# A change to a kernel

A Trainium2 kernel in Tile. Each change is traced through the code before it is run; then its result is given, and at the end why.

## The inputs

From the reference program:

~~~python
D_MODEL = 1024
BATCH = 1
SEQ = 1024
DEPTH = 1
HEAD_DIM = 64
MIX_WIDTH = D_MODEL
ATTN_WIDTH = MIX_WIDTH // 2
FOURIER_WIDTH = MIX_WIDTH - ATTN_WIDTH
N_FOURIER_GROUPS = FOURIER_WIDTH // HEAD_DIM
N_Q_HEADS = ATTN_WIDTH // HEAD_DIM
Q_PER_KV = 4
N_KV_HEADS = N_Q_HEADS // Q_PER_KV
KV_WIDTH = N_KV_HEADS * HEAD_DIM
IN_PROJ_WIDTH = FOURIER_WIDTH + ATTN_WIDTH + 2 * KV_WIDTH
WINDOW = 128
BLOCK = 128
N_BUCKETS = 32
MAX_DISTANCE = 128
N_EXPERTS = 16
CAPACITY_FACTOR = 2
D_EXPERT = 1024
N_ADA = 6
EPS = 1e-6
kernel_name = "hybrid_fourier_window_gqa_ec_moe_block"
_drawn_inputs = setup_inputs
def setup_inputs(seed: int = 0) -> dict:
    key = jax.random.key(seed)
    ks = jax.random.split(key, 18)
    f32 = jnp.float32
    nrm = lambda k, shape, s: jax.random.normal(k, shape, f32) * s
    L, D = DEPTH, D_MODEL
    return {
        "x": nrm(ks[0], (BATCH, SEQ, D), 1.0),
        "c": nrm(ks[1], (BATCH, D), 1.0),
        "rel_bias": nrm(ks[2], (N_BUCKETS, N_Q_HEADS), 0.5),
        "w_ada": nrm(ks[3], (L, D, N_ADA * D), 0.5 * D ** -0.5),
        "b_ada": nrm(ks[4], (L, N_ADA * D), 0.02),
        "norm_mix_g": 1.0 + nrm(ks[5], (L, D), 0.02),
        "norm_ffn_g": 1.0 + nrm(ks[6], (L, D), 0.02),
        "w_in": nrm(ks[7], (L, D, IN_PROJ_WIDTH), D ** -0.5),
        "w_fourier": nrm(ks[8], (L, N_FOURIER_GROUPS, HEAD_DIM, HEAD_DIM), HEAD_DIM ** -0.5),
        "b_fourier": nrm(ks[9], (L, N_FOURIER_GROUPS, HEAD_DIM), 0.02),
        "q_norm_g": 1.0 + nrm(ks[10], (L, HEAD_DIM), 0.02),
        "k_norm_g": 1.0 + nrm(ks[11], (L, HEAD_DIM), 0.02),
        "sink": nrm(ks[12], (L, N_Q_HEADS), 1.0),
        "w_out": nrm(ks[13], (L, MIX_WIDTH, D), MIX_WIDTH ** -0.5),
        "w_router": nrm(ks[14], (L, D, N_EXPERTS), D ** -0.5),
        "w_gate": nrm(ks[15], (L, N_EXPERTS, D, D_EXPERT), D ** -0.5),
        "w_up": nrm(ks[16], (L, N_EXPERTS, D, D_EXPERT), D ** -0.5),
        "w_down": nrm(ks[17], (L, N_EXPERTS, D_EXPERT, D), D_EXPERT ** -0.5),
    }
def setup_inputs(seed=0):
    import zlib
    import numpy as np
    out = dict(_drawn_inputs(seed))
    spreads = {}
    factors = {'rel_bias': 4.848,
     'b_ada': 3.583,
     'norm_mix_g': 8.0,
     'norm_ffn_g': 8.0,
     'b_fourier': 8.0,
     'q_norm_g': 8.0,
     'k_norm_g': 8.0,
     'sink': 8.0}
    for name, (base, spread) in spreads.items():
        noise = np.random.default_rng([zlib.crc32(name.encode()), seed]).standard_normal(out[name].shape)
        drawn = base * np.exp(spread * noise) if base else spread * noise
        out[name] = __import__('jax').numpy.asarray(drawn.astype(out[name].dtype))
    for name, factor in factors.items():
        out[name] = (out[name] * factor).astype(out[name].dtype)
    return out
~~~

## The kernel

This version passes the check below. Parts that the changes do not touch are left out, as marked.

~~~python
import itertools
import math
from contextlib import ExitStack
import numpy as np
import concourse.bass as bass
import concourse.tile as tile
from concourse import mybir
from concourse._compat import with_exitstack
F32 = mybir.dt.float32
F32R = mybir.dt.float32r
BF = mybir.dt.bfloat16
I32 = mybir.dt.int32
AF = mybir.ActivationFunctionType
OP = mybir.AluOpType
AX = mybir.AxisListType
D = 1024
S = 1024
NT = 8
KC = 8
HD = 64
NH = 8
NE = 16
CAP = 128
EPS = 1e-6
NEG = -1.0e30
NOSYNC = mybir.DependencyInfo(mybir.DependencyClass.NoSync, mybir.DependencyReason.DATA)
PINNED = ("PE", "DVE", "Activation", "Pool", "SP")
RAW1, RAW2, RAW3 = 4, 5, 4
SCRATCH = 4096
WLO = (0, 768, 768, 1280, 768, 1280, 768, 768)
VR, SB, PB, WB, YB = 3, 9, 2, 4, 3
OLD = NT - 2
NSW, RATE0, RATE1, RATE2 = 5, 3.0, 2.0, 1.3
TK = 3
EARLY, LATER, HELD = (0, 1, 2, 3, 9, 10), (13, 14, 4, 5, 6, 7, 8), 11
@with_exitstack
def block_kernel(ctx: ExitStack, tc: tile.TileContext, t_in, out):
    nc = tc.nc
    PE, ACT, DVE, POOL, SP = nc.tensor, nc.scalar, nc.vector, nc.gpsimd, nc.sync
    x = t_in["x"][0]
    w_ada, b_ada = t_in["w_ada"][0], t_in["b_ada"]
    w_in, w_out = t_in["w_in"][0], t_in["w_out"][0]
    w_gate, w_up, w_down = t_in["w_gate"][0], t_in["w_up"][0], t_in["w_down"][0]
    out2 = out[0]
    def pool(name, bufs=1, space=None, **kw):
        if space is None:
            return tc.tile_pool(name=name, bufs=bufs, reuse_waits="tile", **kw)
        return tc.tile_pool(name=name, bufs=bufs, space=space, **kw)
    cst = ctx.enter_context(pool("cst"))
    dram = ctx.enter_context(pool("dram", space=bass.MemoryType.DRAM))
    ps = ctx.enter_context(pool("ps", bufs=2, space=bass.MemoryType.PSUM))
    raw1 = ctx.enter_context(pool("raw1", bufs=RAW1))
    def pt(name="pt"):
        return ps.tile([128, 512], F32, name=name, tag="pt", bufs=2)
    def banks(stack, name, **tags):
        p = stack.enter_context(pool(name, space=bass.MemoryType.PSUM))
        return [lambda t=t, n=n: p.tile([128, 512], F32, name=t, tag=t, bufs=n) for t, n in tags.items()]
    def mm3(o, lh, ll, rh, rl, start, stop):
        PE.matmul(o, lh, rh, start=start, stop=False)
        PE.matmul(o, ll, rh, start=False, stop=False)
        return PE.matmul(o, lh, rl, start=False, stop=stop)
    def split(hi, lo, src, eng=None):
        ACT.activation(hi, src, AF.Copy)
        return (eng or DVE).tensor_tensor(lo, src, hi.bitcast(F32), op=OP.subtract)
    def raw(shape):
        return raw1.tile(shape, F32, name="raw", tag="raw")
    ident = cst.tile([128, 128], F32, name="ident")
    c_t = cst.tile([128, 8], F32, name="c_t")
    c_act = cst.tile([128, 8], F32, name="c_act")
    cols = cst.tile([128, 4, 8], F32, name="cols")
    bshc, bscc, ng1c, bfc = (cols[:, i, :] for i in range(4))
    ones = cst.tile([128, 256], F32, name="ones")
    mhalf = cst.tile([128, 16], F32, name="mhalf")
    G1c = cst.tile([128, 8], F32, name="G1c")
    sh1c = cst.tile([128, 8], F32, name="sh1c")
    aff = cst.tile([128, NT, NE], F32, name="aff")
    bestw = cst.tile([128, 32], F32, name="best")
    best = bestw[:, :NE]
    bestT = cst.tile([16, 128], F32, name="bestT")
    SP.dma_start(c_t, t_in["c"].rearrange("b (p j) -> (b p) j", j=8))
    ACT.activation(c_act, c_t, AF.Silu)
    POOL.memset(ones, 1.0)
    POOL.memset(mhalf, -0.5)
    md = dram.tile([4, D], F32, name="md")
    ydf = dram.tile([NT, 128, 4, 128], F32, name="ydf")
    yda = [dram.tile([128, 4, 128], F32, name=f"yda{t}") for t in range(NT)]
    h2d = dram.tile([S, D], F32, name="h2d")
    def mac(acc, u, n, j0):
        for j in range(n):
            w = c_act[:, j0 + j:j0 + j + 1]
            if j0 + j == 0:
                DVE.tensor_scalar(acc, u[:, j, :], w, None, op0=OP.mult)
            else:
                DVE.scalar_tensor_tensor(acc, u[:, j, :], w, acc, op0=OP.mult, op1=OP.add)
    def traced():
        return len(nc.cur_bb.bb.instructions)
    def in_order(start, *engines):
        last = {}
        for i in list(nc.cur_bb.bb.instructions)[start:]:
            e = str(i.engine).split(".")[-1]
            if e in engines:
                if e in last:
                    tc.add_manual_dep(i, last[e].name, NOSYNC, reason="program order")
                last[e] = i
    def drain(g):
        for _ in g:
            pass
    def ada_row(acc, br, px, part, cc):
        col = part * 1024 + cc * 512
        for jh in range(2):
            u = raw([128, 4, 512])
            SP.dma_start(u, w_ada_v[:, jh * 4:jh * 4 + 4, col:col + 512])
            for j in (0, 2):
                mac(acc, u[:, j:j + 2], 2, jh * 4 + j)
                yield
        SP.dma_start(br, b_ada[:, col:col + 512])
        yield
        p = px()
        PE.matmul(p[0:1], ones[:, 0:1], acc, start=True, stop=True)
        DVE.tensor_tensor(br, p[0:1], br, op=OP.add)
        SP.dma_start(md[part - 2:part - 1, cc * 512:cc * 512 + 512], br)
    w_ada_v = w_ada.rearrange("(p j) c -> p j c", j=8)
    w_in_v = w_in.rearrange("(k p) c -> p k c", p=128)
    def rms(pool_, src, name, tag, bufs, eng=None):
        junk = pool_.tile([128, D], BF, name="junk", tag=tag, bufs=bufs)
        ss = pool_.tile([128, 1], F32, name=name + "s", bufs=3)
        ACT.activation(junk, src, AF.Square, accum_out=ss)
        (eng or DVE).tensor_scalar(ss, ss, 1.0 / D, EPS, op0=OP.mult, op1=OP.add)
        rs = pool_.tile([128, 1], F32, name=name + "r", bufs=3)
        POOL.tensor_tensor(rs, ss, mhalf[:, 0:1], op=OP.pow)
        return rs
    p_at, p_u, p_a, p_w, p_f, p_b, p_c = (ExitStack() for _ in range(7))
    at = p_at.enter_context(pool("at", side="right"))
    at0 = p_at.enter_context(pool("at0", side="right"))
    ust = p_u.enter_context(pool("ust", side="right"))
    pu, pv, px = banks(p_a, "psA", pu=4, pv=1, px=1)
    p1 = p_a.enter_context(pool("p1"))
    qn = [at0.tile([128, 512], F32, name=f"qn{t}") for t in range(2)]
    gg = at0.tile([128, 64], F32, name="gg")
    khi = at.tile([128, 2, S], F32R, name="khi")
    klo = at.tile([128, 2, S], F32R, name="klo")
    vf = at.tile([128, NT, 128], F32, name="vf")
    qn += [at.tile([128, 512], F32, name=f"qn{t}") for t in range(2, NT)]
    u_n = [ust.tile([128, 512], F32, name=f"un{t}") for t in range(4)]
    u_hi = ust.tile([128, 4, 512], F32, name="u_hi")
    u_n += [u_hi[:, t, :] for t in range(4)]
    xs = {}
    def stage():
        return p1.tile([128, 1280], F32, name="ws", bufs=2)
    def load_x(t):
        xs[t] = p1.tile([128, D], F32, name="xt", bufs=4)
        SP.dma_start(xs[t], x[t * 128:(t + 1) * 128, :])
    def norm_x(t):
        rs = rms(p1, xs[t], "x", tag="hf", bufs=2)
        ACT.activation(xs[t], xs[t], AF.Copy, scale=rs)
    halves = [((0,), 0, 8), ((1,), 0, 8)] + [((k, k + 1), j, 4) for k in (2, 4, 6) for j in (0, 4)]
    def load_mod(h):
        ks, j, n = halves[h]
        w = len(ks) * 128
        u = raw([128, n, 2, w])
        for i, part in enumerate((1, 0)):
            c0 = part * 1024 + ks[0] * 128
            SP.dma_start(u[:, :, i, :], w_ada_v[:, j:j + n, c0:c0 + w])
        mods[h] = u.rearrange("p j a c -> p j (a c)")
    def mod_mac(h):
        ks, j, n = halves[h]
        if j == 0:
            maccs[ks] = qn[4 + (0, 1, 2, 0, 3, 0, 0)[ks[0]]][:, :len(ks) * 256]
        mac(maccs[ks], mods.pop(h), n, j)
    def mod_sum(*ks):
        acc = maccs.pop(ks)
        mp = pt()
        for i in range(2 * len(ks)):
            PE.matmul(mp[:, 2 * i:2 * i + 2], acc[:, i * 128:i * 128 + 128], ones[:, 0:2], start=True, stop=True)
        msums[ks] = mp
    def mod_cols(*ks):
        mp = msums.pop(ks)
        n = len(ks)
        c = slice(ks[0], ks[0] + n)
        DVE.tensor_tensor(G1c[:, c], mp[:, 0:2 * n:2], bscc[:, c], op=OP.add)
        DVE.tensor_tensor(G1c[:, c], G1c[:, c], ng1c[:, c], op=OP.mult)
        DVE.tensor_tensor(sh1c[:, c], mp[:, 2 * n:4 * n:2], bshc[:, c], op=OP.add)
    def chunk(ts, kc0, nk):
        tp = pt()
        w = len(ts) * 128
        n = nk * w
        for a in range(nk):
            for s_, t in enumerate(ts):
                PE.transpose(tp[:, a * w + s_ * 128:a * w + s_ * 128 + 128],
                             xs[t][:, (kc0 + a) * 128:(kc0 + a + 1) * 128], ident)
        hf = p1.tile([128, 512], F32, name="hf", bufs=2)
        hi = p1.tile([128, 512], F32R, name="hh", bufs=3)
        lo = p1.tile([128, 512], F32R, name="hl", bufs=3)
        for a in range(nk):
            kc = kc0 + a
            ACT.activation(hf[:, a * w:a * w + w], tp[:, a * w:a * w + w], AF.Identity, scale=G1c[:, kc:kc + 1],
                           bias=sh1c[:, kc:kc + 1])
        split(hi[:, :n], lo[:, :n], hf[:, :n], POOL)
        return hi, lo
    px_ = [px]
    def qknorm(t, kk):
        q_n = qn[t]
        ACT.activation(sq[:, 512:], kk, AF.Square)
        ACT.activation(sq[:, :512], q_n, AF.Square)
        qs = ust.tile([128, 10], F32, name="qs", bufs=2)
        DVE.tensor_reduce(qs, sq.rearrange("p (h d) -> p h d", d=64), axis=AX.X, op=OP.add)
        DVE.tensor_scalar(qs, qs, 1.0 / HD, EPS, op0=OP.mult, op1=OP.add)
        qr = ust.tile([128, 10], F32, name="qr", bufs=2)
        POOL.tensor_tensor(qr, qs, mhalf[:, :10], op=OP.pow)
        yield
        yield
        qv = q_n.rearrange("p (h d) -> p h d", d=64)
        POOL.tensor_tensor(qv, qv, qr[:, :8, None].to_broadcast([128, 8, 64]), op=OP.mult)
        kv_ = kk.rearrange("p (h d) -> p h d", d=64)
        POOL.tensor_tensor(kv_, kv_, qr[:, 8:10, None].to_broadcast([128, 2, 64]), op=OP.mult)
        kd = ust.tile([128, 2, 2, 64], F32, name="kd", bufs=2)
        for dup in range(2):
            POOL.tensor_tensor(kd[:, :, dup, :], kv_, gg[:, None, :].to_broadcast([128, 2, 64]), op=OP.mult)
        yield
        yield
        yield
        yield
        p = px_[0]()
        for kv in range(2):
            PE.transpose(p[:, kv * 128:kv * 128 + 128], kd[:, kv].rearrange("p a d -> p (a d)"), ident)
        split(khi[:, :, t * 128:t * 128 + 128], klo[:, :, t * 128:t * 128 + 128],
              p[:, :256].rearrange("p (a b) -> p a b", b=128))
    def load_w(kc):
        r = u_hi.rearrange("p a b -> p (a b)")[:, :1280] if kc % 3 == 2 else stage()
        SP.dma_start(r, w_in_v[:, kc, :])
        return r
    def low_w(kc, r):
        c = WLO[kc]
        for eng, c0, c1 in ((POOL, 0, c), (DVE, c, 1280)):
            if c0 < c1:
                eng.tensor_tensor(w_l[kc][:, c0:c1], r[:, c0:c1], w_h[kc][:, c0:c1].bitcast(F32), op=OP.subtract)
    t0 = traced()
    mods, maccs, msums = {}, {}, {}
    load_mod(0)
    load_x(0)
    load_x(1)
    rows = p1.tile([32, 128], F32, name="rows")
    SP.dma_start(ident, t_in["k_ident"])
    SP.dma_start(rows[0:16], b_ada[:, 0:2048].rearrange("l (j p) -> (l j) p", p=128))
    SP.dma_start(rows[16:24], t_in["norm_mix_g"].rearrange("l (j p) -> (l j) p", p=128))
    SP.dma_start(rows[24:28], t_in["b_fourier"].rearrange("l (j a) d -> (l j) (a d)", a=2))
    wraw = {0: load_w(0)}
    load_mod(1)
    wraw[1] = load_w(1)
    load_mod(2)
    rb = p1.tile([32, 8], F32, name="rb")
    qg, kg = (p1.tile([128, 64], F32, name=n_) for n_ in ("qg", "kg"))
    w_h, w_l = [None] * 8, [None] * 8
    pw = p_w.enter_context(pool("pw"))
    for k in range(8):
        w_h[k], w_l[k] = ((pw if k < 4 else p1).tile([128, 1280], F32R, name=f"w{x}{k}") for x in "hl")
    rs0 = rms(p1, xs[0], "x", tag="hf", bufs=2, eng=POOL)
    rs1 = rms(p1, xs[1], "x", tag="hf", bufs=2, eng=POOL)
    mod_mac(0)
    load_mod(3)
    wraw[2] = load_w(2)
    mod_sum(0)
    p = pt()
    PE.transpose(p[:, :28], rows[:28], ident[:28, :28])
    DVE.tensor_copy(cols.rearrange("p a b -> p (a b)")[:, :28], p[:, :28])
    DVE.tensor_scalar(bscc, bscc, 1.0, None, op0=OP.add)
    for t, r in enumerate((rs0, rs1)):
        DVE.tensor_scalar(xs[t], xs[t], r, None, op0=OP.mult)
    mod_cols(0)
    bg, ada, dfts = [], [], []
    def bg_tick():
        for g in bg:
            next(g, None)
        if ada:
            next(ada[0], None)
    def ada_all():
        for part in (2, 4, 3, 5):
            for cc in range(2):
                yield from ada_row(racc, br[0:1], px, part, cc)
        dfts.append(raw([128, 4, 512]))
        r = raw([128, 768])
        dfts.extend([r[:, 0:512].rearrange("p (j c) -> p j c", j=2), r[:, None, 512:640], r[:, None, 640:768]])
        for i, r in enumerate(dfts):
            SP.dma_start(r, t_in[f"k_dft{i}"].rearrange("(j p) c -> p j c", p=128))
    def project(ts, kc, hs_, o):
        for l, r in ((0, w_h), (1, w_h), (0, w_l)):
            for s_ in range(len(ts)):
                lhs = hs_[l][:, o + s_ * 128:o + s_ * 128 + 128]
                for acc, c0, c1 in zip(accs[s_], (0, 512, 1024), (512, 1024, 1280)):
                    PE.matmul(acc[:, :c1 - c0], lhs, r[kc][:, c0:c1], start=(kc == 0 and l == 0 and r is w_h),
                              stop=(kc == 7 and r is w_l))
    def finish(s_, t):
        au, aq, ak = accs[s_]
        kk = ust.tile([128, 128], F32, name="kk", bufs=2)
        ACT.activation(u_n[t], au, AF.Copy)
        DVE.tensor_copy(qn[t], aq)
        ACT.activation(kk, ak[:, :128], AF.Copy)
        ACT.activation(vf[:, t, :], ak[:, 128:256], AF.Copy)
        bg.append(qknorm(t, kk))
    pair = (0, 1)
    accs = [[pu(), pu(), (pv, px)[s_]()] for s_ in pair]
    def take(k):
        r = wraw.pop(k)
        ACT.activation(w_h[k], r, AF.Copy)
        if WLO[k] == 1280:
            low_w(k, r)
            h = chunk(pair, k, 1)
        else:
            h = chunk(pair, k, 1)
            low_w(k, r)
        if k + 3 < 8:
            wraw[k + 3] = load_w(k + 3)
        hs[k] = h
    def column(h):
        mod_mac(h)
        if h + 3 < 8:
            load_mod(h + 3)
    def scales(*ks):
        mod_sum(*ks)
        mod_cols(*ks)
    hs = {}
    take(0)
    column(1)
    project(pair, 0, hs.pop(0), 0)
    column(2)
    scales(1)
    take(1)
    column(3)
    project(pair, 1, hs.pop(1), 0)
    scales(2, 3)
    take(2)
    column(4)
    take(3)
    column(5)
    project(pair, 2, hs.pop(2), 0)
    scales(4, 5)
    take(4)
    load_x(2)
    column(6)
    project(pair, 3, hs.pop(3), 0)
    take(5)
    column(7)
    load_x(3)
    project(pair, 4, hs.pop(4), 0)
    project(pair, 5, hs.pop(5), 0)
    scales(6, 7)
    take(6)
    norm_x(2)
    take(7)
    project(pair, 6, hs.pop(6), 0)
    nxt = chunk((2,), 0, 4)
    project(pair, 7, hs.pop(7), 0)
    in_order(t0, *PINNED)
    ws = [stage(), stage()]
    sq, racc = ws[0][:, :640], ws[0][:, 640:1152]
    br = ws[1][:, :512]
    for s_ in pair:
        finish(s_, s_)
    SP.dma_start(rb, t_in["rel_bias"])
    oh, brow = racc[0:32], br[0:8]
    SP.dma_start(oh, t_in["k_bucket"])
    SP.dma_start(brow, t_in["k_band"].to_broadcast([8, 512]))
# ... lines 363 to 365 left out
    bd = dram.tile([8, 512], F32, name="bd")
    bd2 = dram.tile([128, 8, 512], F32, name="bd2")
    pfs, dh, dl, folded = [], [], [], []
    def hilo(slot, r, eng=None):
        h = pfs[0].tile([128, 512], F32R, name=f"f{slot}h")
        l = pfs[0].tile([128, 512], F32R, name=f"f{slot}l")
        split(h, l, r, eng)
        return h, l
    def fold(slot, a, b, add=POOL, sub=DVE, low=DVE):
        r = pfs[0].tile([128, 512], F32, name="fd", tag="fd", bufs=2)
        sub.tensor_tensor(r, a, b, op=OP.subtract)
        add.tensor_tensor(a, a, b, op=OP.add)
        return hilo(slot, r, low)
    def basis(p, i, n, wid):
        dh.append(p.tile([128, n, wid], F32R, name=f"dh{i}"))
        dl.append(p.tile([128, n, wid], F32R, name=f"dl{i}"))
    def level0(j):
        split(dh[0][:, j], dl[0][:, j], dfts[0][:, j])
        folded.append(fold(j, u_n[j], u_n[j + 4]))
    seq = [(t, kc) for t in range(2, NT) for kc in (0, 4)]
# ... lines 386 to 426 left out
    bias = pb.tile([128, 8, 384], F32, name="bias")
    SP.dma_start(bias, bass.AP(tensor=bd2.tensor, offset=bd2.offset + 127,
                               ap=[[8 * 512 - 1, 128], [512, 8], [1, 384]]))
    sink = pb.tile([128, NH], F32, name="sink")
    SP.dma_start(sink, t_in["sink"].to_broadcast([128, NH]))
    vring = [(pb.tile([128, 320], F32R, name=f"vh{i}"), pb.tile([128, 320], F32R, name=f"vl{i}")) for i in range(VR)]
    vs = [vring[t % VR] for t in range(NT)]
    pj, lgb, ypb = banks(p_b, "psB", pj=2, lg=3, yp=1)
    def vprep(t):
        h, l = vs[t]
        hv, lv = (o[:, 64:320].rearrange("p (a b) -> p a b", b=128)[:, :, 0:64] for o in (h, l))
        split(hv, lv, vf[:, t, :].rearrange("p (a b) -> p a b", b=64))
    st = {}
    def fourier():
        cs = pf.tile([128, 2, 128], F32, name="cs")
        SP.dma_start(cs, t_in["k_cs"].rearrange("a p c -> p a c"))
        wf = pf.tile([128, 4, 128], F32, name="wf")
        Af = pf.tile([128, 4, 128], F32, name="Af")
# ... lines 445 to 448 left out
        zero2 = pf.tile([128, 2], F32, name="zero2")
        POOL.memset(zero2, 0.0)
        p512 = pf.tile([128, 4, 2], F32, name="p512")
# ... lines 452 to 468 left out
        ABh = pf.tile([128, 2, 4, 128], F32R, name="ABh")
        ABl = pf.tile([128, 2, 4, 128], F32R, name="ABl")
# ... lines 471 to 478 left out
        ph, pl = ([pf.tile([128, 2, 256], F32R, name=f"p2{x}{i}") for i in range(2)] for x in "hl")
        for o in ph + pl:
            DVE.tensor_copy(o[:, 1, 192:194], zero2)
        p1h = pfs[0].tile([128, 4, 512], F32R, name="p1h", tag="dh0")
        p1l = pfs[0].tile([128, 4, 512], F32R, name="p1l", tag="dl0")
        def lower(cc):
            b = lgb()
            for lev, off, wid, n in ((1, 0, 256, 2), (2, 256, 128, 1), (3, 384, 128, 1)):
                for j in range(n):
                    h, l = st[lev, j]
                    mm3(b[:, off:off + wid], h[:, cc * 128:cc * 128 + 128], l[:, cc * 128:cc * 128 + 128],
                        dh[lev][:, j, :], dl[lev][:, j, :], j == 0, j == n - 1)
            return b
        def spread(cc, b):
            h, l = ph[cc % 2], pl[cc % 2]
            ACT.activation(p512[:, cc, :], b[:, 448:449].to_broadcast([128, 2]), AF.Copy)
            for off, dst, wid in ((0, 0, 128), (256, 128, 64)):
                v = b[:, off:off + 2 * wid].rearrange("p (a b) -> p a b", a=2)
                split(h[:, :, dst:dst + wid], l[:, :, dst:dst + wid], v)
            split(h[:, 0, 192:256], l[:, 0, 192:256], b[:, 384:448])
            split(h[:, 1, 193:256], l[:, 1, 193:256], b[:, 449:512])
        def chan(cc):
            h, l = ph[cc % 2], pl[cc % 2]
            q = [pj(), pj()]
            for i in range(2):
                for off, hh, ll in ((0, p1h[:, cc, i * 256:i * 256 + 256], p1l[:, cc, i * 256:i * 256 + 256]),
                                    (256, h[:, i], l[:, i])):
                    mm3(q[i][:, off:off + 256], ABh[:, i, cc], ABl[:, i, cc], hh, ll, True, True)
            return q
        def combine(cc, qa, qb):
            ya = pfs[0].tile([128, 512], F32, name="ya", tag="fd", bufs=2)
# ... lines 510 to 522 left out
        for cc in (2, 3, 0, 1):
            split(p1h[:, cc], p1l[:, cc], b1[cc])
        spread(0, lower(0))
        nxt = lower(1)
        yield
        for cc in range(4):
# ... lines 529 to 536 left out
    def span(t):
        return [b for b in (t - 1, t, t + 1) if 0 <= b < NT]
    def qprep(t, kv):
        pq = pt()
        for hp in range(2):
            PE.transpose(pq[:, hp * 128:hp * 128 + 128], qn[t][:, (kv * 2 + hp) * 128:(kv * 2 + hp + 1) * 128], ident)
        qk = pb.tile([128, 2, 2, 128], F32R, name="qk", bufs=2)
        pqv = pq[:, :256].rearrange("p (a b) -> p a b", b=128)
        for par in range(2):
            hi_r = slice(par * 64, par * 64 + 64)
            lo_r = slice(64 - par * 64, 128 - par * 64)
            ACT.activation(qk[hi_r, :, par, :], pqv[hi_r], AF.Copy)
            DVE.tensor_tensor(qk[lo_r, :, par, :], pqv[hi_r], qk[hi_r, :, par, :].bitcast(F32), op=OP.subtract)
        qks[t, kv] = qk
    def front(t, kv):
# ... lines 552 to 554 left out
        j0 = k0 - (t - 1) * 128
        qk = qks.pop((t, kv))
        m = pb.tile([128, 4], F32, name="m", bufs=4)
        negm = pb.tile([128, 4], F32, name="negm", bufs=4)
        den = pb.tile([128, 4], F32, name="den", bufs=4)
        es = pb.tile([128, 4], F32, name="es", bufs=4)
        rin = pb.tile([128, 4], F32, name="rin", bufs=4)
        sk = sink[:, kv * 4:kv * 4 + 4]
        sbs = []
        for i in range(4):
# ... lines 565 to 567 left out
            sb = pb.tile([128, 384], F32, name="sb", bufs=SB)
# ... lines 569 to 574 left out
        DVE.tensor_tensor(es, sk, m, op=OP.subtract)
# ... lines 576 to 580 left out
        DVE.tensor_tensor(den, den, es, op=OP.add)
# ... lines 582 to 588 left out
    def back(t, kv):
# ... lines 590 to 592 left out
        def flip_p(bi):
            pp = pt()
            for s_, i in enumerate((0, 2, 1, 3)):
                PE.transpose(pp[:, s_ * 128:s_ * 128 + 128], sbs[i][:, bi * 128:bi * 128 + 128], ident)
            ph_ = pb.tile([128, 512], F32R, name="pth", bufs=PB)
            pl_ = pb.tile([128, 512], F32R, name="ptl", bufs=PB)
            split(ph_, pl_, pp)
            return ph_, pl_
        nxt = flip_p(0)
# ... lines 602 to 613 left out
        if po is None:
            ya = pb.tile([128, 2, 128], F32, name="ya", bufs=2)
# ... lines 616 to 624 left out
    def ysplit(t, kv):
        ylive[0] += 1
        h = p3.tile([128, 2, 128], F32R, name="yah", bufs=YB)
        l = p3.tile([128, 2, 128], F32R, name="yal", bufs=YB)
        return h, l
    def load_x2(t):
        xh = raw([128, 2, D])
        SP.dma_start(xh[:, 0], x[t * 128:(t + 1) * 128, :])
        yt = at0.tile([128, 4, 128], F32, name="yt", tag="qn0")
        SP.dma_start(yt, ydf[t])
        yh = p3.tile([128, 4, 128], F32R, name="yh", bufs=2)
        yl = p3.tile([128, 4, 128], F32R, name="yl", bufs=2)
        split(yh, yl, yt)
        xts[t] = xh, yh, yl
    lastx = []
    def oproj(t):
# ... lines 641 to 645 left out
        lhs = [(yh[:, k, :], yl[:, k, :]) for k in range(4)]
        for kv in range(2):
            hl_ = ydone[t, kv]
            if hl_ is None:
                ya = at0.tile([128, 2, 128], F32, name="yb", tag="qn1")
# ... lines 651 to 655 left out
        ss = p3.tile([128, 2], F32, name="ss", bufs=2)
        for hf in range(2):
# ... lines 658 to 671 left out
            junk = at0.tile([128, 512], BF, name="junk", tag="qn1")
# ... lines 673 to 678 left out
        rs = p3.tile([128, 1], F32, name="rs", bufs=2)
        POOL.tensor_tensor(rs, ss[:, 0:1], mhalf[:, 0:1], op=OP.pow)
        x2s[t] = x2, rs
        def normed(c, prev):
            with tc.issue_after(prev.ins):
                DVE.scalar_tensor_tensor(h2[:, c], x2[:, c], rs, G2_r[:, c], op0=OP.mult, op1=OP.mult)
            POOL.tensor_tensor(h2[:, c], h2[:, c], sh2_r[:, c], op=OP.add)
# ... lines 686 to 697 left out
    def x2_flip(t, b, x2):
        if b == 0:
            x2Ts[t] = p3.tile([128, 8, 128], F32, name="x2T", bufs=1)
        p = pt()
        for k in range(4):
            PE.transpose(p[:, k * 128:k * 128 + 128], x2[:, (4 * b + k) * 128:(4 * b + k + 1) * 128], ident)
        ACT.activation(x2Ts[t][:, 4 * b:4 * b + 4].rearrange("p a b -> p (a b)"), p, AF.Copy)
    def tail(t, b0=0):
# ... lines 706 to 711 left out
        for kc in range(8):
            PE.matmul(p[:, :16], x2T[:, kc, :], wrG[:, kc, :], start=(kc == 0), stop=(kc == 7))
        lg = p3.tile([128, 16], F32, name="lg", bufs=2)
        DVE.scalar_tensor_tensor(lg, p[:, :16], rs, cb, op0=OP.mult, op1=OP.add)
        mx = p3.tile([128, 1], F32, name="mx", bufs=2)
        DVE.tensor_reduce(mx, lg, axis=AX.X, op=OP.max, negate=True)
        sm = p3.tile([128, 1], F32, name="sm", bufs=2)
        ex = p3.tile([128, 16], F32, name="ex", bufs=2)
        ACT.activation(ex, lg, AF.Exp, bias=mx, accum_out=sm)
        rsm = p3.tile([128, 1], F32, name="rsm", bufs=2)
# ... lines 722 to 725 left out
    def router_prep():
        n2 = p3.tile([64, 128], F32, name="sb_", bufs=1)[:24]
# ... lines 728 to 732 left out
        c2 = p3.tile([128, 24], F32, name="c2")
# ... lines 734 to 736 left out
        for kc in range(8):
            PE.matmul(p[0:1, :16], c2[:, kc:kc + 1], wr[:, kc, :], start=(kc == 0), stop=(kc == 7))
        row = p3.tile([1, 16], F32, name="row")
# ... lines 740 to 744 left out
    def bitonic(cur, n, stages, last=False):
        for st_ in stages:
            if last and st_ == 1:
                nx = sp[0].tile([32, 128], F32, name="R", bufs=2)[:n]
            else:
                nx = sp[0].tile([64, 128], F32, name="sc", bufs=2)[:n]
# ... lines 751 to 757 left out
    def sort_tiles(t, k):
# ... lines 759 to 762 left out
        a = sp[0].tile([128, 64], F32, name="sa", bufs=1)
# ... lines 764 to 767 left out
        for hf in range(2):
            DVE.tensor_copy(a[hf * w:hf * w + n], p[:n, hf * 64:hf * 64 + 64])
        m = w + n
        s_ = sp[0].tile([128, 64], F32, name="ss_", bufs=1)
# ... lines 772 to 776 left out
        b = sp[0].tile([64, 128], F32, name="sb_", bufs=1)
        DVE.tensor_copy(b[:n, :64], s_[w:m, ::-1])
        c = sp[0].tile([64, 128], F32, name="sc", bufs=2)[:n]
# ... lines 780 to 783 left out
    def top(x_, y_, n):
        r = sp[0].tile([64, 128], F32, name="sc", bufs=2)[:n]
        DVE.tensor_tensor(r, x_, y_[:, ::-1], op=OP.max)
        return (yield from bitonic(r, n, (64, 32, 16, 8, 4, 2, 1), True))
    def halve(R):
        h = sp[0].tile([64, 128], F32, name="sb_", bufs=1)[:32]
        DVE.stream_shuffle(h, R, [(i + 16) % 32 for i in range(32)])
        return (yield from top(R, h, 32))
    def sorter():
        c = yield from sort_tiles(0, 4)
        b = sp[0].tile([64, 128], F32, name="sb_", bufs=1)
        DVE.tensor_copy(b[:32], c[32:64])
        R = yield from top(c[:32], b[:32], 32)
        c = yield from sort_tiles(4, 2)
        R = yield from top(R, c, 32)
        R = yield from halve(R)
        for b in range(4):
            DVE.transpose(bestw[32 * b:32 * b + 32, :], R[:, 32 * b:32 * b + 32])
        DVE.tensor_copy(bestT, R[:16])
# ... lines 803 to 814 left out
        DVE.scalar_tensor_tensor(G2_r, G2_r, 1.0, ng2, op0=OP.add, op1=OP.mult)
        yield from filler2()
    def filler2():
        rate[0] = RATE2
        for t in range(NT):
            for _ in oproj(t):
                for _ in range(2 if t > 4 else 1):
                    next(srt, None)
                yield
    debt, rate = [0.0], [RATE1]
    def tick():
        debt[0] += rate[0]
        while debt[0] >= 1.0:
            debt[0] -= 1.0
            next(fill[0], None)
    ydone, x2s, x2Ts, xts, ylive = {}, {}, {}, {}, [0]
    after = {}
# ... lines 832 to 835 left out
    wo_h, wo_l = ([po0.tile([128, 2, D], F32R, name=f"wo{x}0")] for x in "hl")
    wo_v = w_out.rearrange("(k p) c -> p k c", p=128)
    wo_raw = []
    def wo_load():
        k = len(wo_raw)
        wo_raw.append(raw([128, 2, D]))
        SP.dma_start(wo_raw[k], wo_v[:, 2 * k:2 * k + 2, :])
# ... lines 843 to 853 left out
    for n in range(len(units) + 2):
# ... lines 855 to 857 left out
        if n == NSW:
# ... lines 859 to 868 left out
            g1_r, sh2_r, G2_r = (p3.tile([128, D], F32, name=n_) for n_ in ("g1_r", "sh2_r", "G2_r"))
            wr, wrG = (p3.tile([128, 8, NE], F32, name=n_) for n_ in ("wr", "wrG"))
            cb = p3.tile([128, NE], F32, name="cb")
            for i, r in enumerate((g1_r, sh2_r, G2_r)):
                SP.dma_start(r, md[i:i + 1, :].to_broadcast([128, D]))
            for k in range(1, 4):
                wo_h.append(po.tile([128, 2, D], F32R, name=f"woh{k}"))
                wo_l.append(po.tile([128, 2, D], F32R, name=f"wol{k}"))
# ... lines 877 to 909 left out
    NR = RAW1 + RAW2 + RAW3
    raws, cut = {}, []
    def load(m=None):
# ... lines 913 to 918 left out
        r = rp.tile([128, 2, D], F32, name="raw", tag="raw")
# ... lines 920 to 929 left out
    def cut_unit(eng=None, parts=1):
# ... lines 931 to 935 left out
        h = wp.tile([128, 2, D], F32R, name="wh", bufs=2)
        l = wp.tile([128, 2, D], F32R, name="wl", bufs=2)
# ... lines 938 to 948 left out
    g2_r = wk.tile([128, D], F32, name="g2_r")
    tri = rt.tile([128, 128], BF, name="tri")
    r1 = rt.tile([128, NT, NE], F32, name="r1")
# ... lines 952 to 954 left out
    tri_f = rt.tile([128, 3, 128], F32, name="tri_f")
# ... lines 956 to 958 left out
    ones_b = rt.tile([128, 128], BF, name="ones_b")
    POOL.memset(ones_b, 1.0)
    tok = rt.tile([128, NT, 2], F32, name="tok")
    SP.dma_start(tok, t_in["k_tok"])
    rank0 = tok[:, 0, 1:2]
    rank1 = rt.tile([128, 1], F32, name="rank1")
    DVE.tensor_scalar(rank1, rank0, 1.0, None, op0=OP.add)
    aux = rt.tile([128, NT, NE, 6], BF, name="aux")
    DVE.tensor_copy(aux[:, :, :, 0:2], tok[:, :, None, :].to_broadcast([128, NT, NE, 2]))
    POOL.memset(aux[:, :, :, 5], 0.0)
    def gate_parts(a, b):
        DVE.tensor_copy(aux[:, a:b, :, 2], aff[:, a:b])
        DVE.tensor_tensor(r1[:, a:b], aff[:, a:b], aux[:, a:b, :, 2], op=OP.subtract)
        DVE.tensor_copy(aux[:, a:b, :, 3], r1[:, a:b])
        DVE.tensor_tensor(r1[:, a:b], r1[:, a:b], aux[:, a:b, :, 3], op=OP.subtract)
        DVE.tensor_copy(aux[:, a:b, :, 4], r1[:, a:b])
    pos = rt.tile([128, NT, NE], F32, name="pos")
    sp[0] = rt
    def counted(gq, es):
        m = gq.shape[1]
        n = gq.shape[2]
        p = pa()
        PE.matmul(p[:, :m * n], tri, gq.rearrange("p a e -> p (a e)"), start=True, stop=False)
        for a in range(m - 1):
            PE.matmul(p[:, (a + 1) * n:m * n].rearrange("p (a e) -> p a e", e=n), ones_b,
                      gq[:, a:a + 1, :].to_broadcast([128, m - 1 - a, n]), start=False, stop=(a == m - 2))
        c = rt.tile([128, m, n], F32, name=f"cn{n}")
        DVE.scalar_tensor_tensor(c.rearrange("p a e -> p (a e)"), p[:, :m * n], 1.0, gq.rearrange("p a e -> p (a e)"),
                                 op0=OP.add, op1=OP.mult)
        return c
    def at_least(th, nt, es):
        n = es.stop - es.start
        gq = rt.tile([128, 2 * nt, n], BF, name=f"gq{n}")
        th = th[:, None, :].to_broadcast([128, nt, n])
        DVE.tensor_tensor(gq[:, :nt], aff[:, :nt, es], th, op=OP.is_gt)
        DVE.tensor_tensor(gq[:, nt:], aff[:, :nt, es], th, op=OP.is_equal)
        return gq
    def choose(e):
# ... lines 997 to 1000 left out
        acc = rt.tile([128, 5], F32, name="acc")
        v6, v7 = aff[:, OLD, e:e + 1], aff[:, OLD + 1, e:e + 1]
        def above(a, val):
            junk = rt.tile([128, 256], BF, name="junk", bufs=2)
            return DVE.scalar_tensor_tensor(junk, p[:, :256], val, ones, op0=OP.is_gt, op1=OP.mult, accum_out=acc[:, a:a + 1])
        above(0, best[:, e:e + 1])
        kept = rt.tile([128, 1], BF, name="kept")
# ... lines 1008 to 1013 left out
        edge = rt.tile([128, 1], F32, name="edge")
        e0 = DVE.scalar_tensor_tensor(edge, pn[:, :1], rank1, best[:, e:e + 1], op0=OP.is_equal, op1=OP.mult)
        with tc.issue_after(e0.ins):
            above(3, v7)
            for a, val, w, wid in ((2, v6, below, 128), (4, v7, both, 256)):
                junk = rt.tile([128, 256], BF, name="junk", bufs=2)
# ... lines 1020 to 1028 left out
        DVE.tensor_tensor(a, a, b, op=OP.add)
# ... lines 1030 to 1034 left out
    def thresholds():
# ... lines 1036 to 1038 left out
        R = yield from halve(c)
        R = yield from top(R[:16], bestT, 16)
        yield
        yield
        dg = rt.tile([16, 16], F32, name="dg")
# ... lines 1044 to 1064 left out
    def ahead(la):
        while len(cut) <= step[0] + la and len(cut) < len(units_):
            m = len(cut)
            if 6 <= m < 24 and m % 2 == 0:
                cut_unit(POOL, 2)
            else:
                cut_unit(None, 2 if m == len(units_) - 1 else 1)
    def product(acc, xh, xl, la=3, halves=False):
        n = step[0]
        u = n % 4
        if n:
            drain(itertools.islice(rest, 3))
        ahead(la)
        step[0] += 1
        wh, wl = cut[n]
        for k, hf in ((0, 0), (1, 0), (0, 1), (1, 1)) if halves else ((0, 0), (0, 1), (1, 0), (1, 1)):
            kc = 2 * u + k
            cs_ = slice(hf * 512, hf * 512 + 512)
            mm3(acc[hf], xh[:, kc, :], xl[:, kc, :], wh[:, k, cs_], wl[:, k, cs_], kc == 0, kc == 7)
    def gather_a(e):
        shared = (2, 4, 0, 0)[e] if e < 4 else NT
        oneh = wk.tile([128, NT, 128], BF, name="oneh", bufs=1)
        for t in range(NT):
            (POOL if t < shared else DVE).tensor_scalar(oneh[:, t, :], slots, pos[:, t, e:e + 1], None, op0=OP.is_equal)
        return oneh
    def gather(e, oneh=None):
# ... lines 1091 to 1095 left out
        idx = wk.tile([128, 1], I32, name="idx", bufs=4)
        DVE.tensor_scalar(idx, p[:, 0:1], p[:, 1:2], None, op0=OP.add)
        ax = wk.tile([128, 6], F32, name="ax", bufs=2)
        DVE.tensor_copy(ax, p[:, :6])
        gt = wk.tile([128, 2], F32, name="gt", bufs=4)
        DVE.tensor_tensor(gt[:, 0:1], ax[:, 3:4], ax[:, 4:5], op=OP.add)
        after["v"] = DVE.tensor_tensor(gt[:, 1:2], gt[:, 0:1], ax[:, 2:3], op=OP.add)
        xe = wk.tile([128, D], F32, name="xe", bufs=1)
# ... lines 1104 to 1106 left out
    def flip(src, e):
        h = wk.tile([128, 8, 128], F32R, name=f"t{e % 2}h", bufs=1)
        l = wk.tile([128, 8, 128], F32R, name=f"t{e % 2}l", bufs=1)
        for b in range(2):
            p = pt()
            for k in range(4):
                PE.transpose(p[:, k * 128:k * 128 + 128], src[:, (4 * b + k) * 128:(4 * b + k + 1) * 128], ident)
            split(h[:, 4 * b:4 * b + 4], l[:, 4 * b:4 * b + 4], p.rearrange("p (a b) -> p a b", b=128))
        return h, l
    def put(e, hT):
# ... lines 1117 to 1121 left out
        ys = wk.tile([128, D], F32, name="ys", bufs=1)
        for hf in range(2):
# ... lines 1124 to 1129 left out
        POOL.indirect_dma_start(out=out2, out_offset=bass.IndirectOffsetOnAxis(ap=idx[:, :1], axis=0),
                                in_=ys, in_offset=None, compute_op=OP.add)
# ... lines 1132 to 1137 left out
    c1 = choose(1)
# ... lines 1139 to 1166 left out
    for e in range(NE):
# ... lines 1168 to 1176 left out
        hs = wk.tile([128, D], F32, name="hs", bufs=1)
        for hf in range(2):
# ... lines 1179 to 1186 left out
        for hf in range(2):
# ... lines 1188 to 1195 left out
def _bucket(rel):
    n = np.abs(rel)
    nf = np.maximum(n, 1).astype(np.float32)
    large = 8 + (np.log(nf / np.float32(8)) / np.float32(math.log(16.0)) * np.float32(8)).astype(np.int32)
    large = np.minimum(large, 15)
    return np.where(rel > 0, 16, 0) + np.where(n < 8, n, large)
def constants():
    k = {"k_ident": np.eye(128, dtype=np.float32)}
    s = np.arange(1024, dtype=np.float64)
    def dft(rows, ks):
        ang = (s[:rows, None] * np.asarray(ks)[None, :]) % 1024 * (2 * np.pi / 1024)
        return np.concatenate([np.cos(ang), np.sin(ang)], axis=1)
# ... lines 1208 to 1234 left out
_INS = ["x", "c", "rel_bias", "w_ada", "b_ada", "norm_mix_g", "norm_ffn_g", "w_in", "w_fourier", "b_fourier",
        "q_norm_g", "k_norm_g", "sink", "w_out", "w_router", "w_gate", "w_up", "w_down"]
def kernel(**inputs):
# ... lines 1238 to 1241 left out
    for name, a in [(n, inputs[n]) for n in _INS] + list(constants().items()):
        a = np.ascontiguousarray(a)
        arrays[f"in_{name}_dram"] = a
        t_in[name] = nc.dram_tensor(f"in_{name}_dram", a.shape, mybir.dt.from_np(a.dtype), kind="ExternalInput").ap()
    out = nc.dram_tensor("out_0_dram", (1, S, D), F32, kind="ExternalOutput").ap()
# ... lines 1247 to 1251 left out
~~~

## The check

Each version is built for the chip and then run in the instruction-level simulator with its race detector on. The run must end, and the outputs must be finite and agree with the reference within bounds. A version can fail by a data race, a semaphore race, a deadlock, NaN or inf, wrong values, a read of memory that it has not written, or a refusal by the build. The simulator fills memory that was never written with NaN and refuses most reads of bytes that still belong to an earlier tile. Tile gives a tile its slot at its first write; tiles of one tag take their slots in the order in which the code first writes them, while other ready work may be reordered; a deadlock over slots is found when the kernel is built. The race detector takes semaphore waits and drains, with what follows from them, as order. Queue order serves between TensorE's matmuls and transposes, except in the row-tile case below; on another engine it does not order a compute instruction's write after an earlier compute instruction's read, whatever the distance. It also counts as data races, when nothing orders them, two engines on one PSUM bank and 32-partition quadrant, reads included; two matmuls from different row tiles of one tiling mode into one bank and quadrant; and two Pool instructions in which different Q7 cores both read or both write the same 16 partitions, the cores being counted from each operand's start partition. A wait on an engine's compute instruction covers its earlier compute instructions. Most reads of SBUF or PSUM bytes last written under another tensor's name are refused, padding included.

## Change 1, to the kernel above

~~~diff
--- before.py
+++ after.py
@@ -27,7 +27,6 @@
 PINNED = ("PE", "DVE", "Activation", "Pool", "SP")
 RAW1, RAW2, RAW3 = 4, 5, 4
 SCRATCH = 4096
-WLO = (0, 768, 768, 1280, 768, 1280, 768, 768)
 VR, SB, PB, WB, YB = 3, 9, 2, 4, 3
 OLD = NT - 2
 NSW, RATE0, RATE1, RATE2 = 5, 3.0, 2.0, 1.3
@@ -66,7 +65,7 @@
         return raw1.tile(shape, F32, name="raw", tag="raw")
     ident = cst.tile([128, 128], F32, name="ident")
     c_t = cst.tile([128, 8], F32, name="c_t")
-    c_act = cst.tile([128, 8], F32, name="c_act")
+    c_act = cst.tile([128, 8, 32], F32, name="c_act")
     cols = cst.tile([128, 4, 8], F32, name="cols")
     bshc, bscc, ng1c, bfc = (cols[:, i, :] for i in range(4))
     ones = cst.tile([128, 256], F32, name="ones")
@@ -78,20 +77,16 @@
     best = bestw[:, :NE]
     bestT = cst.tile([16, 128], F32, name="bestT")
     SP.dma_start(c_t, t_in["c"].rearrange("b (p j) -> (b p) j", j=8))
-    ACT.activation(c_act, c_t, AF.Silu)
+    POOL.memset(c_act, 0.0)
+    ACT.activation(c_act[:, :, 0], c_t, AF.Silu)
     POOL.memset(ones, 1.0)
     POOL.memset(mhalf, -0.5)
     md = dram.tile([4, D], F32, name="md")
     ydf = dram.tile([NT, 128, 4, 128], F32, name="ydf")
     yda = [dram.tile([128, 4, 128], F32, name=f"yda{t}") for t in range(NT)]
     h2d = dram.tile([S, D], F32, name="h2d")
-    def mac(acc, u, n, j0):
-        for j in range(n):
-            w = c_act[:, j0 + j:j0 + j + 1]
-            if j0 + j == 0:
-                DVE.tensor_scalar(acc, u[:, j, :], w, None, op0=OP.mult)
-            else:
-                DVE.scalar_tensor_tensor(acc, u[:, j, :], w, acc, op0=OP.mult, op1=OP.add)
+    def part_row(p, g, j, u, start, stop):
+        PE.matmul(p[32 * g:32 * g + 32, :u.shape[-1]], c_act[:, j, :], u, start=start, stop=stop)
     def traced():
         return len(nc.cur_bb.bb.instructions)
     def in_order(start, *engines):
@@ -105,20 +100,30 @@
     def drain(g):
         for _ in g:
             pass
-    def ada_row(acc, br, px, part, cc):
-        col = part * 1024 + cc * 512
-        for jh in range(2):
-            u = raw([128, 4, 512])
-            SP.dma_start(u, w_ada_v[:, jh * 4:jh * 4 + 4, col:col + 512])
-            for j in (0, 2):
-                mac(acc, u[:, j:j + 2], 2, jh * 4 + j)
-                yield
-        SP.dma_start(br, b_ada[:, col:col + 512])
+    def ada_rows(bq, px, part):
+        c0 = part * 1024
+        us = {}
+        def fetch(j):
+            us[j] = raw([128, 2048])
+            SP.dma_start(us[j], w_ada_v[:, j, c0:c0 + 2048])
+        for g in range(4):
+            SP.dma_start(bq[32 * g:32 * g + 1], b_ada[:, c0 + 512 * g:c0 + 512 * g + 512])
+        fetch(0)
+        fetch(1)
         yield
         p = px()
-        PE.matmul(p[0:1], ones[:, 0:1], acc, start=True, stop=True)
-        DVE.tensor_tensor(br, p[0:1], br, op=OP.add)
-        SP.dma_start(md[part - 2:part - 1, cc * 512:cc * 512 + 512], br)
+        for j in range(8):
+            u = us.pop(j)
+            for g in range(4):
+                part_row(p, g, j, u[:, 512 * g:512 * g + 512], j == 0, j == 7)
+            if j + 2 < 8:
+                fetch(j + 2)
+            yield
+            yield
+        DVE.tensor_tensor(bq, p, bq, op=OP.add)
+        for g in range(4):
+            SP.dma_start(md[part - 2 + g // 2:part - 1 + g // 2, (g % 2) * 512:(g % 2) * 512 + 512],
+                         bq[32 * g:32 * g + 1])
     w_ada_v = w_ada.rearrange("(p j) c -> p j c", j=8)
     w_in_v = w_in.rearrange("(k p) c -> p k c", p=128)
     def rms(pool_, src, name, tag, bufs, eng=None):
@@ -163,16 +168,19 @@
             SP.dma_start(u[:, :, i, :], w_ada_v[:, j:j + n, c0:c0 + w])
         mods[h] = u.rearrange("p j a c -> p j (a c)")
     def mod_mac(h):
-        ks, j, n = halves[h]
-        if j == 0:
-            maccs[ks] = qn[4 + (0, 1, 2, 0, 3, 0, 0)[ks[0]]][:, :len(ks) * 256]
-        mac(maccs[ks], mods.pop(h), n, j)
+        ks, j0, n = halves[h]
+        w = len(ks) * 256
+        if j0 == 0:
+            msums[ks] = px()
+        u = mods.pop(h)
+        for j in range(n):
+            part_row(msums[ks], (j0 + j) % 4, j0 + j, u[:, j], j0 + j < 4, j0 + j >= 4)
     def mod_sum(*ks):
-        acc = maccs.pop(ks)
-        mp = pt()
+        mp = msums[ks]
+        acc = qn[4 + (0, 1, 2, 0, 3, 0, 0)[ks[0]]][:, :len(ks) * 256]
+        ACT.activation(acc, mp[:, :len(ks) * 256], AF.Copy)
         for i in range(2 * len(ks)):
             PE.matmul(mp[:, 2 * i:2 * i + 2], acc[:, i * 128:i * 128 + 128], ones[:, 0:2], start=True, stop=True)
-        msums[ks] = mp
     def mod_cols(*ks):
         mp = msums.pop(ks)
         n = len(ks)
@@ -195,7 +203,7 @@
             kc = kc0 + a
             ACT.activation(hf[:, a * w:a * w + w], tp[:, a * w:a * w + w], AF.Identity, scale=G1c[:, kc:kc + 1],
                            bias=sh1c[:, kc:kc + 1])
-        split(hi[:, :n], lo[:, :n], hf[:, :n], POOL)
+        split(hi[:, :n], lo[:, :n], hf[:, :n])
         return hi, lo
     px_ = [px]
     def qknorm(t, kk):
@@ -230,12 +238,9 @@
         SP.dma_start(r, w_in_v[:, kc, :])
         return r
     def low_w(kc, r):
-        c = WLO[kc]
-        for eng, c0, c1 in ((POOL, 0, c), (DVE, c, 1280)):
-            if c0 < c1:
-                eng.tensor_tensor(w_l[kc][:, c0:c1], r[:, c0:c1], w_h[kc][:, c0:c1].bitcast(F32), op=OP.subtract)
+        DVE.tensor_tensor(w_l[kc], r, w_h[kc].bitcast(F32), op=OP.subtract)
     t0 = traced()
-    mods, maccs, msums = {}, {}, {}
+    mods, msums = {}, {}
     load_mod(0)
     load_x(0)
     load_x(1)
@@ -274,9 +279,8 @@
         if ada:
             next(ada[0], None)
     def ada_all():
-        for part in (2, 4, 3, 5):
-            for cc in range(2):
-                yield from ada_row(racc, br[0:1], px, part, cc)
+        for part in (2, 4):
+            yield from ada_rows(br, px, part)
         dfts.append(raw([128, 4, 512]))
         r = raw([128, 768])
         dfts.extend([r[:, 0:512].rearrange("p (j c) -> p j c", j=2), r[:, None, 512:640], r[:, None, 640:768]])
@@ -287,8 +291,9 @@
             for s_ in range(len(ts)):
                 lhs = hs_[l][:, o + s_ * 128:o + s_ * 128 + 128]
                 for acc, c0, c1 in zip(accs[s_], (0, 512, 1024), (512, 1024, 1280)):
-                    PE.matmul(acc[:, :c1 - c0], lhs, r[kc][:, c0:c1], start=(kc == 0 and l == 0 and r is w_h),
-                              stop=(kc == 7 and r is w_l))
+                    first = kc == 0 and l == 0 and r is w_h and not (s_ and c0 == 1024)
+                    PE.matmul(acc[:, :c1 - c0], lhs, r[kc][:, c0:c1], start=first, stop=(kc == 7 and r is w_l),
+                              skip_group_check=c0 == 1024)
     def finish(s_, t):
         au, aq, ak = accs[s_]
         kk = ust.tile([128, 128], F32, name="kk", bufs=2)
@@ -298,62 +303,52 @@
         ACT.activation(vf[:, t, :], ak[:, 128:256], AF.Copy)
         bg.append(qknorm(t, kk))
     pair = (0, 1)
-    accs = [[pu(), pu(), (pv, px)[s_]()] for s_ in pair]
+    both_kv = pv()
+    accs = [[pu(), pu(), both_kv[:, 256 * s_:256 * s_ + 256]] for s_ in pair]
     def take(k):
         r = wraw.pop(k)
         ACT.activation(w_h[k], r, AF.Copy)
-        if WLO[k] == 1280:
-            low_w(k, r)
-            h = chunk(pair, k, 1)
-        else:
-            h = chunk(pair, k, 1)
-            low_w(k, r)
+        h = chunk(pair, k, 1)
+        low_w(k, r)
         if k + 3 < 8:
             wraw[k + 3] = load_w(k + 3)
         hs[k] = h
     def column(h):
         mod_mac(h)
-        if h + 3 < 8:
-            load_mod(h + 3)
+        if h + 4 < 8:
+            load_mod(h + 4)
     def scales(*ks):
         mod_sum(*ks)
         mod_cols(*ks)
     hs = {}
     take(0)
+    load_mod(4)
     column(1)
+    scales(1)
     project(pair, 0, hs.pop(0), 0)
-    column(2)
-    scales(1)
     take(1)
-    column(3)
     project(pair, 1, hs.pop(1), 0)
-    scales(2, 3)
-    take(2)
-    column(4)
-    take(3)
-    column(5)
-    project(pair, 2, hs.pop(2), 0)
-    scales(4, 5)
-    take(4)
-    load_x(2)
-    column(6)
-    project(pair, 3, hs.pop(3), 0)
-    take(5)
-    column(7)
-    load_x(3)
-    project(pair, 4, hs.pop(4), 0)
-    project(pair, 5, hs.pop(5), 0)
-    scales(6, 7)
-    take(6)
-    norm_x(2)
-    take(7)
-    project(pair, 6, hs.pop(6), 0)
-    nxt = chunk((2,), 0, 4)
-    project(pair, 7, hs.pop(7), 0)
+    for k in (2, 4, 6):
+        column(k)
+        column(k + 1)
+        scales(k, k + 1)
+        if k == 6:
+            load_x(3)
+        take(k)
+        take(k + 1)
+        if k == 4:
+            load_x(2)
+        if k == 6:
+            norm_x(2)
+        project(pair, k, hs.pop(k), 0)
+        if k == 6:
+            nxt = chunk((2,), 0, 4)
+        project(pair, k + 1, hs.pop(k + 1), 0)
     in_order(t0, *PINNED)
     ws = [stage(), stage()]
     sq, racc = ws[0][:, :640], ws[0][:, 640:1152]
     br = ws[1][:, :512]
+    POOL.memset(br, 0.0)
     for s_ in pair:
         finish(s_, s_)
     SP.dma_start(rb, t_in["rel_bias"])
~~~

### Trace

1. Hunks in order.
- `WLO` removed: `low_w` and `take` lose the POOL/DVE split.
- `c_act` becomes [128, 8, 32]; POOL zeroes it, ACT writes Silu into `[:, :, 0]`.
- `mac` replaced by `part_row`: fp32 matmul, M=32, into PSUM partitions 32g..32g+32.
- `ada_row` replaced by `ada_rows`: raw tiles [128, 2048], `br` rows 0/32/64/96, one `px` tile, `md`.
- `mod_mac`/`mod_sum`: sums in a `px` tile, copied to `qn[4..7]`, column sums written into the same tile.
- `chunk`, `low_w`: the subtract moves to DVE.
- `ada_all`: parts (2, 4).
- `project`: start flag dropped for `s_`=1, `c0`=1024; `skip_group_check`.
- `accs`: both kv accumulators share one `pv` bank.
- Prologue reordered; `load_mod(h + 4)`; tags raw, px, xt, hf, hh, ws.
- `POOL.memset(br, 0.0)`.

2. `part_row` operands. `c_act[:, j, :]` is [128, 32] with only column 0 non-zero, so partition 32g receives the sum over p of silu(c)[p, j]·u[p, :] and the other 31 rows receive 0. Output starts 0/32/64/96 are the column tiles that the Trainium skill, "TensorE: Matmul & The Clock Gate", allows; all use one row tile. N is 256 or 512, one bank. The memset covers every byte of `c_act` before any read.

3. `mod_mac` flags. h=0: j=0..3 start quadrants 0..3, j=4..7 add and stop. h=2 (j0=0) starts all four, h=3 (j0=4) stops them. The Trainium skill, "PSUM — Partial Sum Buffer", states that a start clears bits over the bank but only in the quadrants written, so the four groups are independent. All 128 partitions of `mp[:, :w]` are written before the ACT copy.

4. `mod_sum` reuses `mp`. The copy to `acc` reads the bank before the M=128 matmuls overwrite columns 0..4n; those matmuls read `acc`, so they follow the copy. Summing 128 partitions adds four partial rows. For ks=(2,3): i=0,1 scale, i=2,3 shift, matching `0:4:2` and `4:8:2`. Each is start+stop, and data survive bit clearing.

5. Shared `pv` bank. At kc=0, l=0, `s_`=0 starts columns 0:256 and clears the bits of the whole bank, all quadrants. `s_`=1 then writes 256:512 without start, finds bits clear and overwrites. No later start hits this bank within the pair. This is the disjoint-column idiom of the PSUM page. The lines that call `project` for tiles 2..7 are left out (386 to 426); `s_`=0 keeps its start there.

6. `px` slot in the prologue (bufs=1). Sequence: mod 0 released at `mod_cols(0)`, mod 1 at `scales(1)`, then each pair by its `scales`, before the next `column`. `accs` no longer holds `px`, which frees it for this use.

7. Raw slots (RAW1=4), under `in_order` pinning. SP order: mod0, mod1, mod2, mod3, mod4, mod5, ... mod4 needs mod0's slot, freed by `mod_mac(0)`, traced earlier. `column(1)` frees mod1 then loads mod5; `column(2)` loads mod6, `column(3)` mod7. Each load follows its freeing reader in trace order, so no cycle forms. Sizes: 8·2·128·4 = 8 KiB and 2048·4 = 8 KiB, unchanged.

8. `w_in` staging. take(k) loads k+3 into the buffer of k (stage for 0,1,3,4,6,7 alternating two slots; `u_hi` for 2,5) after `low_w(k)`. take(0) loads 3 into the slot of 0; take(1) loads 4; take(3) loads 6; take(4) loads 7. Each waits on readers already traced.

9. `hh`/`hl` (bufs=3), `xt` (4). k=2: chunks 2, 3 live, 0 and 1 projected. k=6: chunks 6, 7, then `project(6)`, then `nxt`: three at most. `load_x(2)` at k=4, `load_x(3)` at k=6: four tiles. `norm_x(2)` precedes `chunk((2,), 0, 4)`. `G1c` columns k, k+1 are written by `scales` before take(k). The prologue closes.

10. `br` memset. `ws[1]` takes a stage slot after `low_w`; the memset fills 128×512. Later DMAs write rows 0:8 (`k_band`), then the bias rows. `DVE.tensor_tensor(bq, p, bq)` has one PSUM input and reads only written bytes; the DMA writes rows 32g only. `md` row: part 2 gives 0,0,1,1; part 4 gives 2,2,3,3, columns by g%2, equal to the old `part - 2` mapping for parts 2..5.

11. Does `px` now stay live across yields while another user needs it? Old `ada_row` called `px()` and finished with it without a yield. New `ada_rows` takes `p = px()` and holds it over 16 yields, releasing only at the DVE add. `qknorm` ends with `p = px_[0]()` with `px_ = [px]`, the same tag with one slot. `bg_tick` advances every `qknorm` and `ada[0]` together, so the two interleave in trace order.

12. Timing by ticks. `qknorm` has 6 yields: its transposes are traced on tick 7 after `finish`. `ada_all` holds `px` from its tick 2 to tick 18, takes it again at tick 19 (after one yield, step 18 running the add and the next fetches) until tick 35. Hence `px` is held for about 32 of 35 ticks. `seq` has 12 half-tiles over tiles 2..7, each `finish` adding a `qknorm`. Unless `px_[0]` is redirected, a `qknorm` transpose is almost surely traced inside an ada window.

13. Consequence of such an overlap. The `qknorm` tile is first written after the ada tile, so its transposes wait for release of the ada tile, which needs the later `part_row` matmuls and the DVE add. If the loop region is pinned by `in_order` on PE (`PINNED` holds "PE"), the transpose sits ahead of those matmuls on PE: a cycle. If unpinned, the scheduler may run the ada matmuls first; they need only raw slots and DMAs, and the transposes wait. Even then `kk`, `kd` (bufs=2) only delay, as the ada tile that holds `px` does not depend on them, apart from pinned queues.

14. The deciding lines (386 to 426: the tick count, any reassignment of `px_[0]`, any further `in_order`) are left out. The printed text shows that `px_` is a mutable list, built for redirection, and that the diff leaves these lines unchanged. In the old code both users released `px` within one step, so nothing there needed to keep them apart. Redirection matters once `p_a` closes, or for `qknorm` running during projection.

15. Tick budget. Old `ada_all`: 8 rows × 5 yields = 40; new: 2 × 17 = 34, so `dfts` fills earlier, never later. The two dft raw tiles then need two free raw slots; all fetches are consumed by then. Fetch ring: j+2 is fetched after j is read, three live at most of four.

16. Weighing. The prologue, flags, shapes and initialisation close. One open place remains: the single `px` slot held across yields while `qknorm` asks for the same tag, a build-time deadlock if PE order is pinned there. The printed lines show the pinning only for the prologue, ending before `ws`, so the cycle is possible, not shown. The riskiest new access otherwise is the start-less write to `both_kv[:, 256:512]`, closed by the `s_`=0 start traced just before it. On the printed lines the long hold of `px` against `qknorm` is the one fault with no closing line, and the kernel's habit of pinning order makes the deadlock the likelier result.

Verdict before the run: it deadlocks (chance of passing: 45 in 100).

### Result

The version passed the check. It also gave the right result on a Trainium2 chip.

## Why change 1 passed

A near version read memory that it had not written, or went out of bounds:

~~~text
RuntimeError: Attempt to read data for sbuf tensor ws_555 (id: 108) accessed memory that's potentially conflicting with
  - ws_340 (line 154, id: 86)
~~~

From that version to this one:

~~~diff
--- before.py
+++ after.py
@@ -101,5 +101,5 @@
         for _ in g:
             pass
-    def ada_rows(br, bq, px, part):
+    def ada_rows(bq, px, part):
         c0 = part * 1024
         us = {}
@@ -121,8 +121,8 @@
             yield
             yield
-        DVE.tensor_tensor(br, p, bq, op=OP.add)
+        DVE.tensor_tensor(bq, p, bq, op=OP.add)
         for g in range(4):
             SP.dma_start(md[part - 2 + g // 2:part - 1 + g // 2, (g % 2) * 512:(g % 2) * 512 + 512],
-                         br[32 * g:32 * g + 1])
+                         bq[32 * g:32 * g + 1])
     w_ada_v = w_ada.rearrange("(p j) c -> p j c", j=8)
     w_in_v = w_in.rearrange("(k p) c -> p k c", p=128)
@@ -281,5 +281,5 @@
     def ada_all():
         for part in (2, 4):
-            yield from ada_rows(br, racc, px, part)
+            yield from ada_rows(br, px, part)
         dfts.append(raw([128, 4, 512]))
         r = raw([128, 768])
@@ -349,4 +349,5 @@
     sq, racc = ws[0][:, :640], ws[0][:, 640:1152]
     br = ws[1][:, :512]
+    POOL.memset(br, 0.0)
     for s_ in pair:
         finish(s_, s_)
~~~

The exposed line is `DVE.tensor_tensor(bq, p, bq, op=OP.add)`. It reads all 128 partitions of `bq`, while the bias DMAs fill only `bq[32 * g:32 * g + 1]`, rows 0, 32, 64 and 96. `bq` is a view of a `stage()` tile whose slot last held a `w_in` chunk. The deciding rule is the check's, and the message shows it: most reads of bytes that still belong to an earlier tile are refused, this one among them.

`POOL.memset(br, 0.0)` closes the gap. It writes all 128 × 512 elements under the new tile before the add. Only the four bias rows go to `md`.

The near version passed `racc` as `bq` and had no memset. Its printed writes there are `oh`, which is `racc[0:32]`, and rows 32, 64 and 96: 35 partitions, leaving 93 unwritten. The message fits: a read of `ws_555` meets bytes of `ws_340`. It names no instruction, but the add is the only printed reader of those rows and the one read of them that the repair changes; the only printed `ws` tiles before `ws[0]` and `ws[1]` are the `w_in` staging tiles.

The kernel before the change needed no memset: `mac` wrote all of `racc` at j = 0, and only `br[0:1]` was added. The near version on a chip: not run; its stale rows are never stored.

The trace in hindsight. Step 16 went wrong: "the kernel's habit of pinning order makes the deadlock the likelier result." It assumed an `in_order` over the later loop. The only printed call, `in_order(t0, *PINNED)`, stands before `ws = [stage(), stage()]` and `finish`, so it covers neither `ada_rows` nor `qknorm`. Step 13 had already shown that, unpinned, the `part_row` matmuls need only raw slots and DMAs, so the transposes merely wait. Step 16 itself called the cycle "possible, not shown". The printed lines therefore gave no ground to call a deadlock the likelier result, though with lines 386 to 426 left out they did not prove a pass either.

The long hold of `px` is in the passing version, and the build, which finds slot deadlocks, accepted it. Whether reordering or a change of `px_[0]` keeps the two users apart is not printed.

The counts of steps 12 and 15 hold (6, 34 and 40 yields). Step 10 closed the read of `bq` correctly, but step 16 ranked `both_kv` above it as the riskiest access.

To carry over. When a change widens an operand from one row to all 128 partitions of a tile in a reused slot, check that every partition read is first written under the new tile. A one-slot PSUM tile held across yields supports a deadlock forecast only where a printed line forces the second user ahead of the instructions that release it.
